# A change to a kernel

A Trainium2 kernel in raw Bass. Each change is traced through the code before it is run; then its result is given, and at the end why.

## The inputs

From the reference program:

~~~python
D_MODEL = 1024
BATCH = 1
SEQ = 512
DEPTH = 1
HEAD_DIM = 128
MIX_WIDTH = D_MODEL
GDN_WIDTH = MIX_WIDTH // 2
RET_WIDTH = MIX_WIDTH - GDN_WIDTH
GDN_HEADS = GDN_WIDTH // HEAD_DIM
RET_HEADS = RET_WIDTH // HEAD_DIM
SHORT_CONV = 4
FFN_CONV = 3
D_FF = ((8 * D_MODEL // 3 + 255) // 256) * 256
CHUNK = 64
RET_ROPE_BASE = 10000.0
EPS = 1e-6
IN_SPLITS = (GDN_WIDTH, GDN_WIDTH, GDN_WIDTH, GDN_WIDTH, GDN_HEADS, GDN_HEADS,
             RET_WIDTH, RET_WIDTH, RET_WIDTH, RET_WIDTH)
IN_COLS = 4 * GDN_WIDTH + 2 * GDN_HEADS + 4 * RET_WIDTH
DEPTH_2 = 2
HEAD_DIM_2 = 64
Q_HEADS = 8
KV_HEADS = 2
GROUP = Q_HEADS // KV_HEADS
ATTN_WIDTH = Q_HEADS * HEAD_DIM_2
KV_WIDTH = KV_HEADS * HEAD_DIM_2
WINDOW = 128
BLOCK = 128
POOL_WIDTH = D_MODEL - ATTN_WIDTH
POOL_WINDOWS = (2, 4, 8, 16)
POOL_GROUPS = len(POOL_WINDOWS)
POOL_GC = POOL_WIDTH // POOL_GROUPS
EVEN_IN = ATTN_WIDTH + 2 * KV_WIDTH + ATTN_WIDTH + POOL_WIDTH + POOL_WIDTH
CONV_WIDTH = D_MODEL
CONV_K = 31
def setup_inputs(seed=0):
    out = dict(first_inputs(seed))
    for name, value in second_inputs(seed + 1).items():
        if name != "x":
            out[name + "_2"] = value
    return out
def setup_inputs(seed=0):
    import zlib
    import numpy as np
    out = dict(_drawn_inputs(seed))
    spreads = {}
    factors = {'gdn_norm_w': 4.504, 'mlp_norm_w': 2.939, 'a_sinks_2': 3.802, 'c_ln_b_2': 4.766}
    for name, (base, spread) in spreads.items():
        noise = np.random.default_rng([zlib.crc32(name.encode()), seed]).standard_normal(out[name].shape)
        drawn = base * np.exp(spread * noise) if base else spread * noise
        out[name] = __import__('jax').numpy.asarray(drawn.astype(out[name].dtype))
    for name, factor in factors.items():
        out[name] = (out[name] * factor).astype(out[name].dtype)
    return out
~~~

## The kernel

This version passes the check below. Parts that the changes do not touch are left out, as marked.

~~~python
import math
from contextlib import ExitStack
import numpy as np
import concourse.bass as bass
from concourse import mybir
P = 128
S = 512
D = 1024
KT = D // P
NB = S // P
H = 4
GW = H * P
# ... lines 13 to 31 left out
MUL, ADD, SUB = ALU.mult, ALU.add, ALU.subtract
# ... lines 33 to 41 left out
U1, U2, U3, U4, U5, U6, U7, U8 = 0, 32, 40, 84, 108, 126, 134, 158
UNITS = 166
M1, M2, M3, M4, M5, M6, M7, M8 = 0, 32, 40, 84, 92, 110, 118, 143
PAIRS = UNITS // 2
FILL = {1: 0, 2: 1, 3: 2, 5: 3, 6: 4, 7: 5, 8: 6}
TAP_PHASES = 4
TAP_STEPS = 7
# ... lines 49 to 57 stand in the diff
ROTATED_AT = {16: (16,), 17: (17,), 18: (18,), 19: (19,), 21: (20,), 22: (21, 22), 23: (23,)}
BK = 8
# ... lines 60 to 63 left out
QUADS = (U1, U2, U6, U7)
# ... lines 65 to 82 left out
def m7(n):
    return M7 + n + (1 if n > SHIFT_AFTER else 0)
# ... lines 85 to 91 left out
def build(nc, a, const, out):
    ctx = ExitStack()
    with ctx:
        base = (nc.sbuf_base + 31) // 32 * 32
        def at(name, shape, dt, off):
            return nc.alloc_sbuf_tensor_at(name, shape, dt, offset=base + off)
        def sem(name):
            return ctx.enter_context(nc.semaphore(name))
# ... lines 100 to 102 left out
        XA = at("x_a", [P, KT, 2, S], F32R, 32768)
        AR = 65536
        G = 204800
# ... lines 106 to 108 left out
        ACC = at("acc", [P, S], F32, G + 3072)
# ... lines 110 to 116 left out
        KQ = at("kq", [P, H, 2, S], F32, AR)
# ... lines 118 to 123 left out
        TT = at("tt", [P, NB * H, P], F32, AR + 49152)
# ... lines 125 to 127 left out
        SQ4 = at("sq4", [P, H, S], F32, AR + 65536)
        XZ = at("xz", [P, NB, H, P], F32, AR + 73728)
# ... lines 130 to 138 stand in the diff
        CS = at("cos_sin", [P, 2, S], F32, AR + 96256)
        DR = at("ret_decay", [P, H, S], F32, AR + 100352)
# ... lines 141 to 147 left out
        SM = at("small", [P, 12, 16], F32, G + 7264)
# ... lines 149 to 165 left out
        BEN = SM[:, 6, :]
# ... lines 167 to 206 left out
        CV = at("conv", [P, KT, S], F32, A3 + 17344)
# ... lines 208 to 214 left out
        CT = at("c_t", [P, 2, S], F32, A3 + 50112)
# ... lines 216 to 218 left out
        PS = ctx.enter_context(nc.psum_tensor("ps", [P, 8, S], F32))
        MX = PS[:, 4:8, :]
        MEAN = CT[:, 0, :]
# ... lines 222 to 230 left out
        half_done = sem("half_done")
        bank_free = sem("bank_free")
# ... lines 233 to 262 left out
        rot_ready = sem("ret_rotated")
        rs_filled, rs_ready = sem("ret_s_filled"), sem("ret_s_ready")
# ... lines 265 to 271 stand in the diff
        gate_done, head_gated = sem("gate_silu"), sem("head_gated")
        ff_conv, ff_silu = sem("ff_conv"), sem("ff_silu")
# ... lines 274 to 279 left out
        sig_done = sem("sigmoid_done")
# ... lines 281 to 284 left out
        direct_added, tile_whole = sem("direct_taps_added"), sem("conv_tile_whole")
        shift_sum, shift_filled = sem("shift_sum_ready"), sem("shift_filled")
# ... lines 287 to 298 left out
        def vec(name, k=0):
            c = VEC_AT[name] + k
            return VEC[:, c:c + 1]
        @block.sync
        def _(sp):
# ... lines 304 to 334 left out
            sp.dma_start(ALD[:, 0:4], a["gdn_a_log"][0].rearrange("(a n) -> a n", a=1)
                         .broadcast_to([P, 4])).then_inc(c2_in, 16)
            sp.dma_start(ALD[:, 4:8], a["gdn_dt_bias"][0].rearrange("(a n) -> a n", a=1)
                         .broadcast_to([P, 4])).then_inc(c2_in, 16)
# ... lines 339 to 449 left out
        def _(gp):
# ... lines 451 to 454 left out
            def unit(u):
                split_lo(2 * u)
                split_lo(2 * u + 1)
# ... lines 458 to 531 left out
        def _(act):
# ... lines 533 to 537 left out
            def step(ins):
                steps[0] += 1
                ins.then_inc(achain, 1)
                act.wait_ge(achain, steps[0])
            def split_hi(n, i=None):
# ... lines 543 to 553 left out
                nc.scalar.activation(ring_half(WH, n), raw_half(n), ACT.Copy).then_inc(w_hi, 1)
# ... lines 555 to 563 left out
            def operand_hi(src, dst, scale):
                nc.scalar.activation(dst, src, ACT.Copy, scale=scale).then_inc(op_hi, 1)
# ... lines 566 to 621 left out
            def values(c):
                act.wait_ge(tok_filled, 2 * c + 2)
                for h in range(H):
                    nc.scalar.activation(VB[:, h, :], PS[:, 5, h * P:(h + 1) * P], ACT.Copy,
                                         scale=BETA[:, 4 * c + h:4 * c + h + 1]).then_inc(tokv_ready, 1)
            def new_values(c):
                act.wait_ge(u_filled, c + 1)
                nc.scalar.activation(UU[:, :, :], PS[:, 7, :].rearrange("p (h v) -> p h v", h=H), ACT.Copy) \
                    .then_inc(u_ready, 1)
            def outputs(c):
                act.wait_ge(so_filled, 2 * c + 1)
# ... lines 633 to 642 stand in the diff
                    act.wait_ge(t_filled, 4 * (l - FIRST_LEVEL - 1) + c + 1)
                    t_, ps = (x.rearrange("p h (b two s) -> p h b two s", two=2, s=s)[:, :, :, 0, :]
                              for x in (T[:, 4 * c:4 * c + 4, :],
                                        PS[:, 4 + c, :].rearrange("p (h i) -> p h i", h=H)))
                    nc.scalar.activation(t_, ps, ACT.Copy).then_inc(t_taken, 1)
            def ret_out(h):
                act.wait_ge(ro_filled, h + 1)
                nc.scalar.activation(RV[:, h, :, :].rearrange("p b i -> p (b i)"), PS[:, 6, :], ACT.Copy) \
# ... lines 651 to 660 left out
            for u in range(U1, U2):
# ... lines 662 to 670 left out
                if u == 6:
                    act.wait_ge(silu_done, 4)
                    nc.scalar.activation(SQ4[:, :, :], KQ[:, :, 0, :], ACT.Square).then_inc(sqk, 1)
                if u == 12:
# ... lines 675 to 684 left out
                    nc.scalar.activation(SQ4[:, :, :], KQ[:, :, 1, :], ACT.Square).then_inc(sqk, 1)
# ... lines 686 to 714 left out
                if u == T_AT - 1:
                    act.wait_ge(tt_filled, 1)
                    nc.scalar.activation(TT[:, :, :].rearrange("p a i -> p (a i)"),
                                         MX.rearrange("p b s -> p (b s)"), ACT.Copy).then_inc(tt_ready, 1)
# ... lines 719 to 724 left out
                    ret_norm(0)
                if u == 26:
# ... lines 727 to 733 stand in the diff
                    values(2)
                    outputs(1)
# ... lines 736 to 748 stand in the diff
                    new_values(3)
                    ret_operand(2)
# ... lines 751 to 754 left out
                    for h in range(H):
                        nc.scalar.activation(RR[:, h, :], KQ[:, h, 1, :], ACT.Square).then_inc(rsq_ready, 1)
                    act.wait_ge(bank_free, M1 + 32)
# ... lines 758 to 780 left out
            def from_residual(k):
                act.wait_ge(bank_free, M2 + k + 1)
# ... lines 783 to 815 left out
            def from_down(k):
                act.wait_ge(bank_free, M4 + k + 1)
# ... lines 818 to 853 left out
            for u in range(U5, U6):
# ... lines 855 to 863 left out
                if j == 0:
                    act.wait_ge(vt_filled, 1)
                    nc.scalar.activation(VS[:, :, :], PS[:, 7, :].rearrange("p (b d) -> p b d", b=NB),
                                         ACT.Copy).then_inc(vt_ready, 1)
                if 2 <= j <= 9:
                    act.wait_ge(pt_filled, j - 1)
                    lo = 1 if j - 2 < 2 else 0
                    nc.scalar.activation(PTS[:, :, lo:2, :],
                                         PS[:, 6:8, :].rearrange("p b (t w i) -> p (b t) w i", t=2, w=2)
                                         [:, :, lo:2, :], ACT.Copy).then_inc(pt_ready, 1)
                if 1 <= j <= 8:
                    probs(j - 1)
                if 2 <= j <= 9:
                    b, tp = (j - 2) // 2, (j - 2) % 2
                    act.wait_ge(ov_filled, j - 1)
                    nc.scalar.activation(MIXF[:, 2 * tp:2 * tp + 2, b * P:(b + 1) * P],
                                         PS[:, 6, 0:256].rearrange("p (t i) -> p t i", t=2),
                                         ACT.Copy).then_inc(ov_taken, 1)
                if j >= 0:
                    split_second(u)
                if j == 9:
                    act.wait_ge(py_filled, 1)
                    for g in range(4):
                        nc.scalar.activation(PL[:, g, :], MX[:, g, :], ACT.Copy,
                                             scale=vec("pool_scale", g)).then_inc(py_taken, 1)
                    act.wait_ge(bank_free, M5 + 10)
# ... lines 890 to 894 left out
                if j >= 9:
                    g = j - 9
                    act.wait_ge(bank_free, M5 + 14 + g + 1)
# ... lines 898 to 900 left out
            act.wait_ge(bank_free, M5 + 18)
# ... lines 902 to 907 left out
            for u in range(U6, U7):
                splits(u)
                k = u - U6
                if k == 1:
                    nc.scalar.activation(DCWH[:, :, :], DCW[:, DIRECT:CK, :], ACT.Copy).then_inc(tap_rounded, 1)
                if k >= 1:
                    act.wait_ge(bank_free, M6 + k)
                    square(4, k - 1, Y[:, k - 1, :], SQ3[:, (k - 1) % 2, :])
            table(LN_EXP_SET)
            act.wait_ge(half_done, 2 * U7)
# ... lines 918 to 930 left out
            def gated(k):
                act.wait_ge(bank_free, m7(2 * k + 1) + 1)
# ... lines 933 to 938 left out
                nc.scalar.activation(GH[:, k % 2, HEAD:], GLU[:, k % 2, :], ACT.Copy).then_inc(g_hi, 1)
            def gate_silu(n):
                act.wait_ge(bank_free, m7(n) + 1)
                nc.scalar.activation(GT3[:, n - 16, :], GT3[:, n - 16, :], ACT.Silu).then_inc(gate_done, 1)
            def later_phases(k):
                act.wait_ge(cv_filled, k + 1)
                for r in range(4):
                    nc.scalar.activation(CV[32 * r:32 * r + 32, k, :], PS[96:128, 4 + r, :], ACT.Copy) \
                        .then_inc(cv_copied, 1)
                if k > 0:
                    act.wait_ge(tile_whole, k)
                for r in range(4):
                    for q in (2, 1):
                        nc.scalar.activation(PH[32 * r:32 * r + 32, q - 1, :], PS[32 * q:32 * q + 32, 4 + r, :],
                                             ACT.Copy).then_inc(cv_copied, 1)
            def ln_square(k):
                act.wait_ge(centered, k + 1)
                if k >= 2:
                    act.wait_ge(lsq_added, max(1, k - 2))
                nc.scalar.activation(LSQ[:, k % 2, :], CV[:, k, :], ACT.Square).then_inc(lsq_ready, 1)
            def ln_tile(k):
                act.wait_ge(ln_in, k + 1)
                nc.scalar.activation(CV[:, k, :], CV[:, k, :], ACT.Silu, bias=vec("ln_b", k),
                                     scale=vec("ln_g", k)).then_inc(ln_done, 1)
            def ln_operand(k):
                act.wait_ge(op_src, 32 + k + 1)
                operand_hi(CV[:, k, :], XB[:, k, 0, :], 1.0)
            for n in range(24):
# ... lines 967 to 979 stand in the diff
                    if n - 1 >= 16:
                        gate_silu(n - 1)
                if n >= 2:
# ... lines 983 to 988 stand in the diff
                    step(nc.scalar.activation(LOGVAR, ACC[:, :], ACT.Ln, bias=CB[:, 0:1]))
                    nc.scalar.activation(RLN, LOGVAR, ACT.Exp, scale=-0.5).then_inc(rstd_ready, 1)
# ... lines 991 to 1000 left out
            def x_by_token(k):
                act.wait_ge(rest_filled, k + 1)
                nc.scalar.activation(REST[:, :, k * P:(k + 1) * P],
                                     PS[:, REST_BANK[k], :].rearrange("p (b f) -> p b f", b=NB),
                                     ACT.Copy).then_inc(rest_taken, 1)
# ... lines 1006 to 1044 left out
        def _(dve):
# ... lines 1046 to 1048 left out
            def step(ins):
                steps[0] += 1
                ins.then_inc(dchain, 1)
                dve.wait_ge(dchain, steps[0] if late[0] is None else late[0] + steps[0])
# ... lines 1053 to 1058 left out
            def accumulate(st, k, sq):
                n = squares_before(st) + k
                dve.wait_ge(sq_ready, n + 1)
                if k == 0:
                    v.tensor_copy(ACC[:, :], sq).then_inc(acc_done, 1)
                else:
                    dve.wait_ge(acc_done, n)
                    v.tensor_tensor(ACC[:, :], ACC[:, :], sq, ADD).then_inc(acc_done, 1)
# ... lines 1067 to 1086 left out
            def conv_tile(u):
# ... lines 1088 to 1090 left out
                v.tensor_tensor(x, PS[:, u % 4, :], RSTD[:, :], MUL).then_inc(bank_free, 1)
                dve.wait_ge(bank_free, u + 1)
# ... lines 1093 to 1105 left out
            def rotate_first(u):
# ... lines 1107 to 1110 left out
                v.stream_shuffle(SC[:, u % 2, :], PS[:, u % 4, :], SWAP).then_inc(bank_free, 1)
            def rotate_second(u):
                h, d = rotated(u)
                dve.wait_ge(bank_free, u + 1)
                step(v.tensor_tensor(SC[:, u % 2, :], SC[:, u % 2, :], CS[:, 1, :], MUL))
                v.tensor_tensor(d, d, SC[:, u % 2, :], ADD).then_inc(rot_ready, 1)
# ... lines 1117 to 1161 left out
            def eliminate(k):
# ... lines 1163 to 1166 left out
                step(v.tensor_tensor(XP[:, :, 0:w], XS[:, :, 0:w],
                                     DB[:, :, k:k + 1].broadcast_to([P, 16, w]), MUL))
# ... lines 1169 to 1176 left out
                        .then_inc(rs_ready, 1)
            def keys(c):
# ... lines 1179 to 1186 stand in the diff
                if c > 0:
                    v.tensor_tensor(QD[:, :, :], KQ[:, :, 1, c * P:(c + 1) * P],
                                    EB[:, 4 * c:4 * c + 4, :], MUL).then_inc(qd_ready, 1)
            def state(c):
                dve.wait_ge(so_filled, 2 * c + 2)
                for h in range(H):
                    ps = PS[:, 7, h * P:(h + 1) * P]
                    if c == 0:
                        ins = v.tensor_copy(ST8[:, h, :], ps)
                    else:
                        ins = v.scalar_tensor_tensor(out=ST8[:, h, :], in0=ST8[:, h, :],
# ... lines 1198 to 1203 stand in the diff
                    v.tensor_tensor(AB[:, :], PS[0:16, 7, :], RSTD[0:16, :], MUL).then_inc(ab_rows, 1)
                if u == 8:
# ... lines 1206 to 1208 left out
                    step(v.tensor_tensor(ABT, ABT, abt[:, :, 1, :], ADD))
                    v.tensor_copy(RCOL[:, :], PS[:, 6, 0:NB]).then_inc(rcol_ready, 1)
                    spm, spr, spb = (x.rearrange("p (c h) -> p c h", h=H) for x in (SPM, SPR, SPB))
                    step(v.tensor_tensor(spr, ABT[:, :, 0:4],
                                         ALD[:, 4:8].unsqueeze(1).broadcast_to([P, NB, H]), ADD))
# ... lines 1214 to 1216 left out
                if u == 12:
# ... lines 1218 to 1229 left out
                    v.tensor_tensor(KQ[:, :, 0, :], KQ[:, :, 0, :], R4[:, :, :], MUL).then_inc(kq_normed, 1)
                if u == 13:
# ... lines 1232 to 1236 left out
                    v.tensor_tensor(KQ[:, :, 1, :], KQ[:, :, 1, :], R4[:, :, :], MUL).then_inc(kq_normed, 1)
                if u == 14:
# ... lines 1239 to 1241 left out
                    v.tensor_tensor(TT[:, :, :], MX16, lastdim(GC), SUB).then_inc(x1_ready, 1)
                    dve.wait_ge(x1_ready, 1)
                    v.tensor_scalar(T[:, :, :], TT[:, :, :], 0.0, None, ALU.min).then_inc(dmm_ready, 1)
                    v.tensor_scalar(M[:, :, :], TT[:, :, :], 0.0, None, ALU.max).then_inc(dmm_ready, 1)
                if u == 16:
# ... lines 1247 to 1259 left out
                    v.tensor_tensor(T[:, :, :].rearrange("p a (b c) -> p a b c", c=BK),
                                    XD[:, :, :].unsqueeze(2).broadcast_to([P, 16, P // BK, BK]),
# ... lines 1262 to 1264 left out
                if u in RET_GAP:
                    ret_scores(RET_GAP.index(u))
# ... lines 1267 to 1272 stand in the diff
                if not 12 <= u < 15 and not 17 <= u < 24:
                    tile_done(u)
# ... lines 1275 to 1278 left out
                elif u < 15:
                    pass
                elif u == 15:
                    dve.wait_ge(rcol_ready, 1)
                    for b in range(NB):
                        v.tensor_scalar(RV[:, :, b, :], PS[:, b, :].rearrange("p (h d) -> p h d", h=H),
                                        RCOL[:, b:b + 1], None, MUL).then_inc(bank_free, 1)
# ... lines 1286 to 1290 left out
                elif u < 24:
                    for n in ROTATED_AT.get(u, ()):
# ... lines 1293 to 1296 left out
                else:
                    v.tensor_tensor(GT[:, u - 24, :], PS[:, u % 4, :], RSTD[:, :], MUL).then_inc(bank_free, 1)
                if u == 1:
                    dve.wait_ge(c2_in, 80)
# ... lines 1301 to 1306 stand in the diff
                        o = RV[:, h, :, :].rearrange("p b i -> p (b i)")
                        step(v.tensor_tensor(o, o, RR[:, h, :], MUL))
# ... lines 1309 to 1312 left out
            for h in range(H):
                dve.wait_ge(rsq_ready, 1 + h + 1)
                o = KQ[:, h, 1, :]
                v.scalar_tensor_tensor(out=o, in0=o, scalar=vec("gdn_norm_w"), in1=GT[:, 4 + h, :],
# ... lines 1317 to 1328 left out
            for k in range(KT):
                tile_done(U2 + k)
                dve.wait_ge(x2_in, 16)
                v.tensor_tensor(RES[:, k, :], PS[:, (M2 + k) % 4, :], XT2[:, k, :], ADD) \
                    .then_inc(bank_free, 1)
                if k >= 1:
                    after_residual(k - 1)
            dve.wait_ge(bank_free, M2 + KT)
# ... lines 1337 to 1341 left out
            with dve.Fori(0, 11) as i:
                late[0] = i * PER
                for j in range(4):
# ... lines 1345 to 1349 left out
                    v.tensor_tensor(x, PS[:, j, :], RSTD[:, :], MUL).then_inc(bank_free, 1)
                    dve.wait_ge(bank_free, i * 4 + (M3 + j + 1))
# ... lines 1352 to 1370 left out
            for k in range(KT):
                tile_done(U4 + 6 * (k // 2) + 4 + k % 2)
                v.tensor_tensor(RES[:, k, :], PS[:, (M4 + k) % 4, :], RES[:, k, :], ADD).then_inc(bank_free, 1)
# ... lines 1374 to 1378 left out
                else:
                    dve.wait_ge(accw_done, k)
                    v.tensor_tensor(ACCW[:, :], ACCW[:, :], SQW[:, k % 2, :], ADD).then_inc(accw_done, 1)
# ... lines 1382 to 1476 left out
            for k in range(KT):
# ... lines 1478 to 1482 left out
                v.tensor_copy(Y[:, k, :], PS[:, (M6 + k) % 4, :]).then_inc(bank_free, 1)
# ... lines 1484 to 1487 left out
            def evict(n):
                tile_done(U7 + n)
                t = ABUF[:, n % 4, :] if n < 16 else GT3[:, n - 16, :]
                v.tensor_tensor(t, PS[:, m7(n) % 4, :], RSTD[:, :], MUL).then_inc(bank_free, 1)
            def glu(k):
                dve.wait_ge(bank_free, m7(2 * k) + 1)
# ... lines 1494 to 1518 left out
            def add_phases(k):
                late_by = TAP_PHASES - 1
                dve.wait_ge(direct_added, k + 1)
                for r in range(4):
                    dve.wait_ge(cv_copied, 12 * k + 4 + 2 * r + 2)
                    y = CV[32 * r:32 * r + 32, k, late_by:S]
                    v.tensor_tensor(y, PS[0:32, 4 + r, 0:S - late_by], y, ADD).then_inc(cv_ready, 1)
                dve.wait_ge(cv_ready, 4 * k + 4)
                for q in (2, 1):
# ... lines 1528 to 1532 left out
                    else:
                        ins.then_inc(tile_whole, 1)
            def center(k):
                dve.wait_ge(tile_whole, k + 1)
                v.scalar_tensor_tensor(out=CV[:, k, :], in0=CV[:, k, :], scalar=vec("dw_b", k), in1=MEAN,
                                       op0=ADD, op1=SUB).then_inc(centered, 1)
            def add_centered(k):
                dve.wait_ge(centered, k + 1)
                ins = v.tensor_tensor(DSUM, CV[:, 0, :] if k == 1 else DSUM, CV[:, k, :], ADD)
                if k < KT - 1:
                    step(ins)
                else:
                    ins.then_inc(dsum_ready, 1)
            def add_ln_square(k):
                dve.wait_ge(lsq_ready, k + 1)
                if k >= 2:
                    dve.wait_ge(lsq_added, k - 1)
                v.tensor_tensor(SSUM, LSQ[:, 0, :] if k == 1 else SSUM, LSQ[:, k % 2, :], ADD).then_inc(lsq_added, 1)
            def ln_statistics():
# ... lines 1552 to 1557 left out
                v.tensor_scalar(ACC[:, :], ACC[:, :], 0.0, None, ALU.max).then_inc(var_ready, 1)
# ... lines 1559 to 1561 left out
            def ln_scaled(k):
                dve.wait_ge(rstd_ready, 7)
                v.tensor_tensor(CV[:, k, :], CV[:, k, :], RLN, MUL).then_inc(ln_in, 1)
            def ln_gated(k):
                dve.wait_ge(ln_done, k + 1)
                dve.wait_ge(gate_done, 7 + k + 1)
                v.tensor_tensor(CV[:, k, :], CV[:, k, :], GT3[:, k, :], MUL).then_inc(op_src, 1)
            def ln_low(k):
                dve.wait_ge(op_src, 32 + k + 1)
                operand_lo(48 + k, CV[:, k, :], XB[:, k, 1, :], XB[:, k, 0, :])
            for n in range(24):
                if n == SHIFT_AFTER + 1:
                    dve.wait_ge(shift_filled, 1)
# ... lines 1575 to 1614 stand in the diff
                    shift(1)
                    ln_scaled(0)
# ... lines 1617 to 1635 left out
            def weighted(g, b):
                dve.wait_ge(ysq_done, 4 * g + b + 1)
                v.tensor_tensor(YTOK[:, b, g * 512:(g + 1) * 512], PS[:, (M8 + b) % 4, :],
                                WPOST[:, g * 512:(g + 1) * 512], MUL).then_inc(bank_free, 1)
            for b in range(NB):
                weighted(0, b)
            v.tensor_scalar(AS[:, 1, 0:NB], AS[:, 0, 0:NB], 1.0 / D, EPS, MUL, ADD).then_inc(yss_ready, 1)
            dve.wait_ge(rest_taken, KT)
            for b in range(NB):
# ... lines 1645 to 1648 left out
                dve.wait_ge(bank_free, M8 + 4 + b + 1)
                for g in (1, 0):
                    y = YTOK[:, b, g * 512:(g + 1) * 512]
                    v.scalar_tensor_tensor(out=y, in0=y, scalar=AS[:, 3, b:b + 1],
                                           in1=REST[:, b, g * 512:(g + 1) * 512],
                                           op0=MUL, op1=ADD).then_inc(ot_ready, 1)
        @block.tensor
        def _(pe):
            mm, tr = nc.tensor.matmul, nc.tensor.transpose
# ... lines 1658 to 1664 left out
            def half_unit(n, out, X, k0, kn, first, last, fill=None, later=None, midst=None):
                for s_ in (w_hi, w_lo):
                    pe.wait_ge(s_, n + 1 if later is None else later + (n + 1))
# ... lines 1668 to 1676 left out
            def deltanet_ssq():
                pe.wait_ge(tokk_ready, 4)
                pe.wait_ge(tokv_ready, 16)
                pe.wait_ge(o_ready, 4)
                for h in range(H):
                    pe.wait_ge(rsq_ready, 1 + h + 1)
                    mm(PS[:, 4 + h, :], ONES[:, :], RR[:, h, :], start=True, stop=True).then_inc(rssq_filled, 1)
            def four_halves(m, X, fill, k0):
                for k in range(2):
                    operand(8 * fill + k0 + k)
                    for j in range(4):
                        if k == 0:
                            if k0 == 0:
                                pe.wait_ge(bank_free, m + j - 3)
                            pe.wait_ge(w_hi, 2 * U7 + k0 + j + 1)
                            pe.wait_ge(w_lo, 2 * U7 + k0 + j + 1)
# ... lines 1693 to 1723 left out
            def unit(u, m, X, fill=None, later=None, mlater=None, midway=None, between=None, third=None):
                for q in QUADS:
                    if 0 <= u - q < 4:
                        if u == U1:
                            two_units(q, m, X, 0, 0, fill)
                            two_units(q, m, X, 0, 2)
                            two_units(q, m, X, 4, 0, fill)
                            two_units(q, m, X, 4, 2, midway=midway)
                        if q == U1:
                            return
                        if u == U7:
                            four_halves(m, X, fill, 0)
                            four_halves(m, X, fill, 4)
                        if q == U7:
                            return
                        if u == q:
                            for j in range(4):
                                if m >= 4:
                                    pe.wait_ge(bank_free, m + j - 3)
                                half_unit(2 * q + j, PS[:, (m + j) % 4, :], X, 0, 4, True, False,
                                          fill if j == 0 else None)
                                if j == 0 and u == U2:
                                    deltanet_ssq()
                        if q == U2:
                            if u == q:
                                two_units(q, m, X, 4, 0, fill)
                                two_units(q, m, X, 4, 2)
                            return
                        half_unit(2 * q + 4 + u - q, PS[:, m % 4, :], X, 4, 4, False, True,
                                  fill if u == q else None)
                        return
                if m >= 4:
                    pe.wait_ge(bank_free, m - 3 if mlater is None else mlater + (m - 3))
                out = PS[:, m % 4, :]
                half_unit(2 * u, out, X, 0, 4, True, False, fill, later)
                if between is not None:
                    between()
                half_unit(2 * u + 1, out, X, 4, 4, False, True, fill, later, third)
# ... lines 1762 to 1800 left out
            def pre1_stat():
                pe.wait_ge(acc5_ready, KT - 1)
                mm(PS[:, 7, :], ONES[:, :], ACC[:, :], start=True, stop=True).then_inc(stat_filled, 1)
            def final_stats():
                stat(2)
                pe.wait_ge(accw_done, KT)
                mm(PS[:, 6, :], ONES[:, :], ACCW[:, :], start=True, stop=True).then_inc(stat_filled, 1)
# ... lines 1808 to 1854 left out
            def level(l):
# ... lines 1856 to 1882 left out
                for c in range(NB):
                    pe.wait_ge(xs_ready, n + c + 1)
                    for h in range(H):
# ... lines 1886 to 1889 left out
                        else:
                            for r in halves:
                                ins = mm(PS[r, 4 + c, 256 + h * 32:256 + (h + 1) * 32], T[r, a_, r],
                                         XZ[r, c, h, 0:32], start=True, stop=True)
                    ins.then_inc(txp_filled, 1)
            def by_token(c):
                if c >= 1:
                    pe.wait_ge(tokk_ready, c)
                    pe.wait_ge(tokv_ready, 4 * c)
                for j, bank in ((0, 4), (1, 5)):
                    for h in range(H):
# ... lines 1901 to 1928 stand in the diff
                    o = PS[:, 6, h * P:(h + 1) * P]
                    ins = mm(o, UU[:, h, :], QKT[:, 4 * c + h, :], start=True, stop=(c == 0))
                    if c >= 1:
                        ins = mm(o, ST8[:, h, :], QD[:, h, :], start=False, stop=True)
                ins.then_inc(so_filled, 1)
                if c < NB - 1:
                    if c == 0:
                        pe.wait_ge(tokk_ready, 1)
                    for h in range(H):
                        ins = mm(PS[:, 7, h * P:(h + 1) * P], KD[:, h, :], UU[:, h, :], start=True, stop=True)
                    ins.then_inc(so_filled, 1)
            def ret_ssq(r):
                pe.wait_ge(rsq_ready, 1)
                pe.wait_ge(tokk_ready, r + 1)
                pe.wait_ge(tokv_ready, 4 * (r + 1))
                for h in range(2):
                    ins = mm(PS[:, 4 + h, :], ONES[:, :], RR[:, 2 * r + h, :], start=True, stop=True)
                ins.then_inc(rssq_filled, 1)
            for u in range(U1, U2):
                if 12 <= u < 16:
                    wide_half(2 * u, XA)
                    wide_half(2 * u + 1, XA)
                elif u == T_AT:
                    unit(u, u, XA, between=t_transposes)
# ... lines 1953 to 1959 stand in the diff
                    pe.wait_ge(ab_split, 2)
                    pe.wait_ge(rstd_ready, 1)
                    for k in range(KT):
                        if k > 0:
                            mm(PS[0:8, 7, :], ABW[:, k, 0:8], XA[:, k, 1, :], start=False, stop=False)
                        ins = mm(PS[0:16, 7, :], ABW[:, k, :], XA[:, k, 0, :], start=k == 0, stop=k == KT - 1)
                        if k == 0:
                            mm(PS[0:8, 7, :], ABW[:, k, 0:8], XA[:, k, 1, :], start=False, stop=False)
# ... lines 1968 to 1975 left out
                if u == 12 or u == 13:
# ... lines 1977 to 1980 left out
                    if u == 13:
                        pe.wait_ge(r4_ready, 1)
                        pe.wait_ge(gu_ready, 1)
                        mm(PS[:, 4, 0:16], UPPER, GG, start=True, stop=True).then_inc(gc_filled, 1)
# ... lines 1985 to 2021 left out
                if u == 26:
                    pe.wait_ge(rr_ready, 1)
# ... lines 2024 to 2030 stand in the diff
                    pe.wait_ge(rr_ready, 2)
# ... lines 2032 to 2038 stand in the diff
                    out_and_state(2)
                if u == 31:
                    out_and_state(3)
            for k in range(KT):
                unit(U2 + k, M2 + k, XA, fill=1 if k == 0 else None)
            unit(U3, M3, XB, fill=2)
            pe.wait_ge(rr_ready, 2 + H)
            stat(1)
            for j in range(1, 4):
                unit(U3 + j, M3 + j, XB)
# ... lines 2049 to 2053 left out
            with pe.Fori(0, 2) as i:
                for j in range(12):
                    g, t, o = j // 2 % 3, j % 2, j // 6
                    m = M4 + 2 * o + t
                    if g == 0:
                        pe.wait_ge(bank_free, i * 4 + (m - 3))
# ... lines 2060 to 2098 left out
            def attend(j):
                if j == 0:
                    pe.wait_ge(bank_free, M5 + 6)
# ... lines 2102 to 2130 left out
            def conv_part(k):
                pe.wait_ge(g_hi, k + 1)
                pe.wait_ge(g_lo, k + 1)
                pe.wait_ge(tapw_ready, 2 * k + 2)
                if k >= 1:
                    pe.wait_ge(cv_ready, 4 * k)
                else:
                    pe.wait_ge(rstd_ready, 6)
                for j in range(TAP_STEPS):
                    for part, g in ((0, GH), (0, GL), (1, GH)):
                        for r in range(4):
                            p = slice(32 * r, 32 * r + 32)
                            first, last = j == 0 and part == 0 and g is GH, j == TAP_STEPS - 1 and part == 1
                            w = TW0[p, part, j, :] if k == 0 else TW[p, k % 4, part, j, :]
                            ins = mm(PS[:, 4 + r, :], w,
                                     g[p, k % 2, TAP_PHASES * j:TAP_PHASES * j + S], start=first, stop=last)
                ins.then_inc(cv_filled, 1)
            def shift_mean():
                pe.wait_ge(bank_free, M7 + SHIFT_AFTER + 1 - 3)
                pe.wait_ge(shift_sum, 1)
                mm(PS[:, (M7 + SHIFT_AFTER + 1) % 4, :], ONES[:, :], ACC[:, :], start=True, stop=True) \
                    .then_inc(shift_filled, 1)
            def ln_sums():
                pe.wait_ge(cv_ready, 4 * KT)
                pe.wait_ge(dsum_ready, 1)
                mm(PS[:, 7, :], ONES[:, :], DSUM, start=True, stop=True).then_inc(lnsum_filled, 1)
# ... lines 2157 to 2165 stand in the diff
                    ln_sums()
            def x_by_token(k):
# ... lines 2168 to 2254 left out
~~~

## The check

Each version is built for the chip and then run in the instruction-level simulator with its race detector on. The run must end, and the outputs must be finite and agree with the reference within bounds. A version can fail by a data race, a semaphore race, a deadlock, NaN or inf, wrong values, a read of memory that it has not written, or a refusal by the build. The simulator fills memory that was never written with NaN and refuses most reads of bytes that still belong to an earlier tile.

## Change 1, to the kernel above

~~~diff
--- before.py
+++ after.py
@@ -49,9 +49,9 @@
 DIRECT = CK - TAP_PHASES * TAP_STEPS
 HEAD = TAP_PHASES * (TAP_STEPS - 1)
 GPW = S + HEAD
-CONV_AFTER = {2 * k + 4: k for k in range(KT)}
+CONV_WITHIN = {2 * k + 4: k for k in range(1, KT)}
 SHIFT_AFTER = 8
-SQUARES_AT = {11: (0, 1), 13: (2, 3), 15: (4,), 17: (5,), 18: (6,)}
+SQUARES_AT = {10: (0, 1), 12: (2, 3), 14: (4,), 16: (5,), 18: (6,), 19: (7,)}
 SUMS_AFTER = 20
 REST_BANK = [4, 5, 4, 5, 6, 7, 4, 5]
 RET_GAP = [21, 22, 23, 24]
@@ -130,9 +130,7 @@
         LB = at("lb", [P, NB * H, P], F32, AR + 73728)
         RR = at("rr", [P, H, S], F32, AR + 73728)
         VB = at("vb", [P, H, P], F32, AR + 81920)
-        KB = at("kb", [P, H, P], F32, AR + 83968)
         KD = at("kd", [P, H, P], F32, AR + 86016)
-        NW = at("nw", [P, H, P], F32, AR + 88064)
         UU = at("uu", [P, H, P], F32, AR + 90112)
         QD = at("qd", [P, H, P], F32, AR + 92160)
         ST8 = at("state", [P, H, P], F32, AR + 94208)
@@ -265,7 +263,7 @@
         ro_filled, ro_ready = sem("ret_o_filled"), sem("ret_o_ready")
         rsq_ready, rssq_filled, rr_ready = sem("ret_sq"), sem("ret_ssq_filled"), sem("ret_rstd")
         tok_filled, tokv_ready, tokk_ready = sem("tok_filled"), sem("tok_v_ready"), sem("tok_k_ready")
-        nw_filled, nw_ready = sem("nw_filled"), sem("nw_ready")
+        ks_filled, vb_corrected = sem("key_state_filled"), sem("values_corrected")
         u_filled, u_ready = sem("u_filled"), sem("u_ready")
         qd_ready = sem("qd_ready")
         so_filled, o_ready, s_ready = sem("so_filled"), sem("gdn_o_ready"), sem("state_ready")
@@ -633,10 +631,6 @@
                 nc.scalar.activation(KQ[:, :, 1, c * P:(c + 1) * P],
                                      PS[:, 6, :].rearrange("p (h i) -> p h i", h=H), ACT.Copy) \
                     .then_inc(o_ready, 1)
-            def weights_t(c):
-                act.wait_ge(nw_filled, c)
-                nc.scalar.activation(NW[:, :, :], PS[:, 6, :].rearrange("p (h c) -> p h c", h=H), ACT.Copy) \
-                    .then_inc(nw_ready, 1)
             def inverse_columns(l):
                 s = 1 << l
                 for c in range(NB):
@@ -727,7 +721,6 @@
                     values(1)
                     outputs(0)
                 if u == 27:
-                    weights_t(1)
                     ret_norm(1)
                 if u == 28:
                     new_values(1)
@@ -736,13 +729,11 @@
                 if u == 29:
                     act.wait_ge(bank_free, M1 + 28)
                     nc.scalar.activation(GT[:, 0:4, :], GT[:, 0:4, :], ACT.Silu).then_inc(gate_done, 1)
-                    weights_t(2)
                 if u == 30:
                     new_values(2)
                     values(3)
                     outputs(2)
                 if u == 31:
-                    weights_t(3)
                     act.wait_ge(half_done, 2 * U2 - 1)
                     ret_operand(0)
                     ret_operand(1)
@@ -967,13 +958,11 @@
                 u = U7 + n
                 if n >= 3:
                     split_hi(2 * u + 3)
-                if n - 1 in CONV_AFTER:
-                    later_phases(CONV_AFTER[n - 1])
+                if n == 5:
+                    later_phases(0)
                 if n == 3:
                     stat(5)
                     gated(0)
-                if n == 20:
-                    ln_square(7)
                 if n >= 4:
                     if n - 1 < 16 and n % 2 == 0:
                         gated(n // 2 - 1)
@@ -983,6 +972,8 @@
                     split_hi(2 * u + 4)
                 for k in SQUARES_AT.get(n, ()):
                     ln_square(k)
+                if n in CONV_WITHIN:
+                    later_phases(CONV_WITHIN[n])
                 if n == 21:
                     table(LN_EXP_SET)
                     act.wait_ge(var_ready, 1)
@@ -1179,8 +1170,6 @@
                 kt = PS[:, 4, :].rearrange("p (h d) -> p h d", h=H)
                 dve.wait_ge(tok_filled, 2 * c + 1)
                 if c > 0:
-                    step(v.tensor_tensor(KB[:, :, :], kt, BEN[:, 4 * c:4 * c + 4].unsqueeze(2)
-                                         .broadcast_to([P, H, P]), MUL))
                     state(c - 1)
                 v.tensor_tensor(KD[:, :, :], kt, KDC[:, 4 * c:4 * c + 4].unsqueeze(2)
                                 .broadcast_to([P, H, P]), MUL).then_inc(tokk_ready, 1)
@@ -1198,6 +1187,14 @@
                                                      scalar=EB[:, 4 * c + h, P - 1:P], in1=ps,
                                                      op0=MUL, op1=ADD)
                 ins.then_inc(s_ready, 1)
+            def corrected(c):
+                dve.wait_ge(tokv_ready, 4 * (c + 1))
+                dve.wait_ge(ks_filled, c)
+                for h in range(H):
+                    ins = v.scalar_tensor_tensor(out=VB[:, h, :], in0=PS[:, 6, h * P:(h + 1) * P],
+                                                 scalar=BEN[:, 4 * c + h:4 * c + h + 1], in1=VB[:, h, :],
+                                                 op0=MUL, op1=ADD)
+                ins.then_inc(vb_corrected, 1)
             for u in range(U1, U2):
                 if u == 4:
                     dve.wait_ge(ab_filled, 1)
@@ -1267,6 +1264,7 @@
                 if u in (24, 26, 28, 30):
                     keys((u - 24) // 2)
                 if u == 31:
+                    corrected(3)
                     for h in range(H):
                         operand_lo(8 + h, RV[:, h, :, :].rearrange("p b i -> p (b i)"), XA[:, h, 1, :],
                                    XA[:, h, 0, :])
@@ -1301,6 +1299,8 @@
                     v.tensor_copy(ABW[:, :, 0:8], ABR[:, :, :]).then_inc(ab_split, 1)
                     dve.wait_ge(ab_split, 1)
                     v.tensor_tensor(ABW[:, :, 8:16], ABR[:, :, :], f32(ABW[:, :, 0:8]), SUB).then_inc(ab_split, 1)
+                if u in (27, 29):
+                    corrected((u - 25) // 2)
                 if u == 29:
                     dve.wait_ge(rr_ready, 2)
                     for h in range(H):
@@ -1575,40 +1575,43 @@
                     v.tensor_scalar(MEAN, PS[:, (M7 + SHIFT_AFTER + 1) % 4, :], 1.0 / (2 * P), None, MUL) \
                         .then_inc(bank_free, 1)
                     dve.wait_ge(bank_free, M7 + SHIFT_AFTER + 2)
-                if n - 1 in CONV_AFTER:
-                    k = CONV_AFTER[n - 1]
+                k = 0 if n == 5 else CONV_WITHIN.get(n)
+                if n == SHIFT_AFTER + 1:
+                    dve.wait_ge(shift_filled, 1)
+                    v.tensor_scalar(MEAN, PS[:, (M7 + SHIFT_AFTER + 1) % 4, :], 1.0 / (2 * P), None, MUL) \
+                        .then_inc(bank_free, 1)
+                    dve.wait_ge(bank_free, M7 + SHIFT_AFTER + 2)
+                if k is not None:
                     add_direct(k)
                 evict(n)
-                if n - 1 in CONV_AFTER:
+                if k is not None:
                     add_phases(k)
                 if n < 16 and n % 2 == 1:
                     glu(n // 2)
-                if n - 1 in CONV_AFTER:
-                    if k == 0:
-                        dve.wait_ge(tile_whole, 1)
-                        step(v.tensor_scalar(ACC[:, :], CV[:, 0, :], vec("dw_b", 0), None, ADD))
-                    elif k == 1:
-                        dve.wait_ge(tile_whole, 2)
-                        v.scalar_tensor_tensor(out=ACC[:, :], in0=CV[:, 1, :], scalar=vec("dw_b", 1),
-                                               in1=ACC[:, :], op0=ADD, op1=ADD).then_inc(shift_sum, 1)
-                    elif k == 2:
-                        for c in range(3):
-                            center(c)
-                        add_centered(1)
-                        add_centered(2)
+                if k == 0:
+                    dve.wait_ge(tile_whole, 1)
+                    step(v.tensor_scalar(ACC[:, :], CV[:, 0, :], vec("dw_b", 0), None, ADD))
+                elif k == 1:
+                    dve.wait_ge(tile_whole, 2)
+                    v.scalar_tensor_tensor(out=ACC[:, :], in0=CV[:, 1, :], scalar=vec("dw_b", 1),
+                                           in1=ACC[:, :], op0=ADD, op1=ADD).then_inc(shift_sum, 1)
+                elif n == SHIFT_AFTER + 1:
+                    for c in range(3):
+                        center(c)
+                    add_centered(1)
+                    add_centered(2)
+                elif k is not None and k >= 3:
+                    center(k)
+                    add_centered(k)
+                    if k == 3:
+                        add_ln_square(1)
+                    elif k == 4:
+                        add_ln_square(2)
+                        add_ln_square(3)
                     else:
-                        center(k)
-                        if k == 3:
-                            add_ln_square(1)
-                        elif k == 4:
-                            add_ln_square(2)
-                            add_ln_square(3)
-                        elif k < KT - 1:
-                            add_ln_square(k - 1)
-                        add_centered(k)
-                        if k == KT - 1:
-                            add_ln_square(k - 1)
-                            add_ln_square(k)
+                        add_ln_square(k - 1)
+                if n == 19:
+                    add_ln_square(KT - 1)
                 if n == SUMS_AFTER:
                     ln_statistics()
                     shift(0)
@@ -1901,28 +1904,26 @@
                         src = KQ[:, h, 0, c * P:(c + 1) * P] if j == 0 else V[:, h, c * P:(c + 1) * P]
                         ins = tr(PS[:, bank, h * P:(h + 1) * P], src, IDENT[:, :])
                     ins.then_inc(tok_filled, 1)
-            def weights_t(c):
-                pe.wait_ge(tokk_ready, c + 1)
+            def key_state(c):
+                pe.wait_ge(s_ready, c)
                 pe.wait_ge(o_ready, c)
                 for h in range(H):
-                    ins = mm(PS[:, 6, h * P:(h + 1) * P], KB[:, h, :], TT[:, 4 * c + h, :], start=True, stop=True)
-                ins.then_inc(nw_filled, 1)
+                    ins = mm(PS[:, 6, h * P:(h + 1) * P], KQ[:, h, 0, c * P:(c + 1) * P], ST8[:, h, :],
+                             start=True, stop=True)
+                ins.then_inc(ks_filled, 1)
             def new_values(c):
                 pe.wait_ge(tokv_ready, 4 * (c + 1))
                 if c >= 1:
-                    pe.wait_ge(nw_ready, c)
+                    pe.wait_ge(vb_corrected, c)
                     pe.wait_ge(s_ready, c)
                 for h in range(H):
-                    o = PS[:, 7, h * P:(h + 1) * P]
-                    ins = mm(o, TT[:, 4 * c + h, :], VB[:, h, :], start=True, stop=(c == 0))
-                    if c >= 1:
-                        ins = mm(o, NW[:, h, :], ST8[:, h, :], start=False, stop=True)
+                    ins = mm(PS[:, 7, h * P:(h + 1) * P], TT[:, 4 * c + h, :], VB[:, h, :], start=True, stop=True)
                 ins.then_inc(u_filled, 1)
             def out_and_state(c):
                 pe.wait_ge(u_ready, c + 1)
                 if c >= 1:
                     pe.wait_ge(qd_ready, c)
-                    pe.wait_ge(nw_ready, c)
+                    pe.wait_ge(vb_corrected, c)
                 else:
                     pe.wait_ge(ro_ready, 4)
                 for h in range(H):
@@ -1953,7 +1954,7 @@
                 elif u == 26:
                     unit(u, u, XA, between=lambda: new_values(0))
                 elif u == 31:
-                    unit(u, u, XA, between=lambda: weights_t(3), third=lambda: new_values(3))
+                    unit(u, u, XA, between=lambda: key_state(3), third=lambda: new_values(3))
                 else:
                     unit(u, u, XA, fill=0 if u == 0 else None, midway=0)
                 if u == 5:
@@ -2024,7 +2025,7 @@
                     by_token(1)
                     out_and_state(0)
                 if u == 27:
-                    weights_t(1)
+                    key_state(1)
                     ret_ssq(1)
                 if u == 28:
                     new_values(1)
@@ -2032,7 +2033,7 @@
                     by_token(2)
                     out_and_state(1)
                 if u == 29:
-                    weights_t(2)
+                    key_state(2)
                 if u == 30:
                     new_values(2)
                     by_token(3)
@@ -2157,9 +2158,10 @@
                 pe.wait_ge(lsq_added, KT - 1)
                 mm(PS[:, 6, :], ONES[:, :], SSUM, start=True, stop=True).then_inc(lnsum_filled, 1)
             for n in range(24):
-                unit(U7 + n, m7(n), XA, fill=5 if n == 0 else None)
-                if n in CONV_AFTER:
-                    conv_part(CONV_AFTER[n])
+                unit(U7 + n, m7(n), XA, fill=5 if n == 0 else None,
+                     between=(lambda: conv_part(CONV_WITHIN[n])) if n in CONV_WITHIN else None)
+                if n == 4:
+                    conv_part(0)
                 if n == SHIFT_AFTER:
                     shift_mean()
                 if n == SUMS_AFTER:
~~~

### Trace

1. Hunks, in diff order.
 - Tables: `CONV_AFTER` becomes `CONV_WITHIN = {6:1, 8:2, ..., 18:7}`, and `SQUARES_AT` moves to 10, 12, 14, 16, 18, 19.
 - SBUF: `KB` and `NW` are removed.
 - Semaphores: `nw_*` become `ks_filled` and `vb_corrected`.
 - ACT: `weights_t` and its three calls go. `later_phases(0)` runs at n == 5 and the others after the squares.
 - DVE: the `KB` product goes. `corrected(c)` updates `VB` from PSUM bank 6 and is called at u = 27, 29, 31.
 - DVE last loop: `k` is chosen anew, an `if n == SHIFT_AFTER + 1` block writes `MEAN` and raises `bank_free`, and the centre and square schedule moves.
 - PE: `key_state` replaces `weights_t` on bank 6, `new_values` is one product into bank 7, and `conv_part` runs between the halves of a unit.

2. Who writes the operands of `key_state(1)`? It reads `KQ[:, h, 0, 128:256]` and `ST8`. `pe.wait_ge(s_ready, c)` gives 1, from `state(0)` in `keys(1)` at u = 26. Bank 6 was drained by `outputs(0)`, for which it has `pe.wait_ge(o_ready, c)`. The product contracts d and gives token by value, the layout of `VB`. Closed for c = 1. For c = 3, `s_ready` 3 comes from `keys(3)` at u = 30, and key_state(3) runs within PE unit 31.

3. Is the `VB` update ordered? `corrected(c)` waits `tokv_ready` 4(c+1) and `ks_filled` c. For c = 3 these are 16 and 3. `values(3)` is at ACT u = 30, and DVE reaches `corrected(3)` before its own tile 31, whose first half already precedes `key_state(3)`. PE `new_values` then waits `vb_corrected` c. `out_and_state` waits the same count before overwriting bank 6. `KB` has no printed reader left. `VB` is rewritten by `values(c+1)` only after `tok_filled` from `by_token(c+1)`, issued after `new_values(c)`; the PE page says matmuls complete in order. The algebra is the same with `BEN` applied per token before `TT`. This closes.

4. Can the convolution schedule stall? `conv_part(k)` at PE n = 2k+4 needs `g_hi` k+1, from ACT `gated(k)` at n = 2k+2, and `cv_ready` 4k, from `add_phases(k-1)` at DVE n = 2k+2 (k = 1: n = 5 is used for tile 0, still earlier than 6). For k = 7 at n = 18: `cv_ready` 28 from `add_phases(6)` at n = 16. The `lambda` reads n when called inside the same trip, so late binding does no harm. No cycle.

5. Do the squares line up? DVE n = 9 centres 0, 1, 2. ACT n = 10 squares 0 and 1, and DVE n = 10 adds 1. ACT n = 12 squares 2 and 3: tile 3 was centred at n = 10 and `lsq_added` 1 is met. DVE n = 12 adds 2 and 3. ACT n = 19 squares 7, centred at n = 18, and DVE n = 19 adds it. `lsq_added` reaches 7, as `ln_sums` wants.

6. What does DVE trip n = 9 do now? The unchanged head of the loop is `if n == SHIFT_AFTER + 1:`, `dve.wait_ge(shift_filled, 1)`, then the `MEAN` product with `.then_inc(bank_free, 1)`. The `MEAN` product and its `.then_inc(bank_free, 1)` are context in the diff, and all these lines stay. The added lines hold the same block under the same condition. So at n = 9 `MEAN` is written twice with the same value, and `bank_free` is raised twice.

7. The count by hand: before n = 9, evict(8) leaves 118 + 9 = 127. The first block gives 128, and its wait for `M7 + SHIFT_AFTER + 2` = 128 is met. The second gives 129. evict(9) gives 130, whereas `m7(9) + 1` = 129. From here each tile's count is one above what its readers expect, since `m7` allows for one shift slot only.

8. Does the second block stall? `shift_filled` 1 is already met and the value 128 is passed. There is no hang, and surplus counts cannot make a `wait_ge` starve.

9. Does another wait cover the readers? Take `gate_silu(16)`: `act.wait_ge(bank_free, m7(n) + 1)` asks for 118 + 17 + 1 = 136. With the surplus, evict(15) already gives 136. ACT at n = 17 then activates `GT3[:, 0, :]` in place while DVE evict(16) may not have written it. ACT's printed work before it at n = 16 is `later_phases(6)`, which waits `cv_filled` 7 and `tile_whole` 6, neither raised after evict(16). The last trip behaves alike: `gate_silu(23)` asks 143, met by evict(22).

10. Is PE hit too? A unit waits `bank_free >= m - 3`. Unit 12 has m = 131, bank 3, and waits for 128, which the first `MEAN` block already gives. The second `MEAN` product reads bank 3 after that count, so that wait no longer covers it. Unit 17 has m = 136 and waits for 133 to reuse bank 0 from m = 132 (unit 13). evict(12) now gives 133, so that wait no longer proves evict(13) has read bank 0. `conv_part` waits hide some such cases, but not the ACT reader in step 9. On DVE itself `glu(4)` waits 127 for tile 8, already met. The Vector page warns that queue order does not make a same-engine read after write safe, and the rest of `glu` is left out.

11. Weighing: the delta-rule rewrite and the square schedule hold on the printed lines. The doubled shift block leaves `bank_free` one too high from n = 9 onward. All printed increments at that stage come from DVE in order, so this is no contest of increments between engines; it is a wait met one tile early. Unordered accesses to `GT3`, and to PSUM banks, follow, and the race detector should report these before values are compared. The forecast is a data race, with wrong values as the lesser alternative.

Verdict before the run: it fails with a data race (chance of passing: 4 in 100).

### Result

The version failed with a data race.

~~~text
RaceCondition: Single-core race (core 0)
READ(a_buf_138) without proper synchronization with prior op WRITE(a_buf_138) which is DVE instruction #784, but this READ is only synchronized with DVE instructions through #783.
Prior Instruction I-4052 : DVE TensorTensor wait:S[half_done]>=288 out=[dt.float32@a_buf_138_set+512:[[2048, 128], [1, 512]]] in=[dt.float32@ps_set:[[4096, 128], [1, 512]], dt.float32@rstd_55_set:[[512, 128], [1, 512]]] op=AluOpType.mult  update:S[bank_free]++1
Current Instruction I-2334 : ACT Activation wait:S[bank_free]>=129 out=[dt.float32@a_buf_138_set+512:[[2048, 128], [1, 512]]] in=[dt.float32@a_buf_138_set+512:[[2048, 128], [1, 512]], 0, 1, 0] func=ActivationFunctionType.Sigmoid  update:S[sigmoid_done]++1
~~~

## Trying a fix

Steps 6 and 7 found it. DVE's `half_done` >= 288 marks evict(9), the write to `ABUF` slot 1; ACT's Sigmoid reads that slot after `bank_free` >= 129, `m7(9) + 1`. The surplus increment lets evict(8) satisfy this. Only the added copy must go.

~~~diff
--- before.py
+++ after.py
@@ -1577,9 +1577,4 @@
                     dve.wait_ge(bank_free, M7 + SHIFT_AFTER + 2)
                 k = 0 if n == 5 else CONV_WITHIN.get(n)
-                if n == SHIFT_AFTER + 1:
-                    dve.wait_ge(shift_filled, 1)
-                    v.tensor_scalar(MEAN, PS[:, (M7 + SHIFT_AFTER + 1) % 4, :], 1.0 / (2 * P), None, MUL) \
-                        .then_inc(bank_free, 1)
-                    dve.wait_ge(bank_free, M7 + SHIFT_AFTER + 2)
                 if k is not None:
                     add_direct(k)
~~~

With one `MEAN` block, evict(8) leaves 127, the shift 128 and evict(9) 129, so every later reader's count again includes its own tile, and bank 3 is freed at 128. The remaining block still precedes the centring at n = 9. The new convolution and square schedule stays, and its printed waits are met without a cycle. The remaining risk is a second fault in left-out parts of `glu`, `gated` or the tap preparation that this race hid. Chance of passing: 88 in 100.

The patched version passed the check.

The run confirms the repair in the simulator; the patched version was not run on a chip. The patch cures the fault: each tile's count again includes its own evict, and the change gives up nothing but the repeated lines. One detail of the cause is wrong: "lets evict(8) satisfy this" should name the second `MEAN` product, since tile 8 leaves 127. The second fault feared in left-out lines did not appear.

## Why change 1 failed

The deciding rule comes from the code: a counted wait by itself protects its reader only if its count cannot be reached before the producing instruction's own increment, or one ordered after that instruction. Before the change one shift block stood between tiles 8 and 9, the single slot that `m7` allows for, so each wait for `m7(n) + 1` took in its own tile.

A chip is exposed too: the Trainium skill's architecture overview says the engines run independently and unsynchronized access to the same memory is a real hazard.

The trace in hindsight. The forecast of a data race was right. Steps 6 and 7 decided it, with the duplicated block and the count one too high.

One statement in step 9 is false: "The last trip behaves alike: `gate_silu(23)` asks 143". The last trip, n = 23, calls `gate_silu(22)`, which asks 142, met early by `evict(21)`. The count 143, met by `evict(22)`, is right for 23, but that call is not printed. Step 9 also passed over an earlier reader, `gated(4)`, which is the one that the message names.

The PE bank reuse in step 10 is not named by the message; the patched version lacks the surplus and the second `MEAN` read, so both doubts go with the lines. Its pass also supports steps 2 to 5 in the simulator. Step 10 left `glu` open on left-out lines.

To carry over. When a change moves or re-adds a block that increments a counted semaphore, check whether the old copy still stands in the context lines, and recount the first consumer's wait after it against the increment of its own producer.
